# A change to a kernel

A Trainium2 kernel in raw Bass. Each change is traced through the code before it is run; then its result is given, and at the end why.

## The inputs

From the reference program:

~~~python
D_MODEL = 1024
BATCH = 1
SEQ = 256
DEPTH = 2
N_EVEN = (DEPTH + 1) // 2
N_ODD = DEPTH // 2
EPS = 1e-6
GDN_HEADS = D_MODEL // 256
GDN_DK = 128
GDN_DV = 128
GDN_CONV = 4
GDN_CHUNK = 64
SB_HEADS = D_MODEL // 128
SB_DH = 64
SB_BLOCK = 128
RET_HEADS = D_MODEL // 256
RET_DK = 256
RET_DV = 512
RET_CHUNK = 128
ROPE_BASE = 10000.0
FFN_HIDDEN = ((8 * D_MODEL // 3 + 255) // 256) * 256
GDN_QK = GDN_HEADS * GDN_DK
GDN_VW = GDN_HEADS * GDN_DV
SB_W = SB_HEADS * SB_DH
HYB_SPLITS = (GDN_QK, GDN_QK, GDN_VW, GDN_VW, GDN_HEADS, GDN_HEADS, SB_W, SB_W, SB_W)
HYB_IN = sum(HYB_SPLITS)
CONV_CH = 2 * GDN_QK + GDN_VW
MIX_W = GDN_VW + SB_W
RET_QK = RET_HEADS * RET_DK
RET_VW = RET_HEADS * RET_DV
RET_SPLITS = (RET_QK, RET_QK, RET_VW, RET_VW)
RET_IN = sum(RET_SPLITS)
MIX_WIDTH = D_MODEL
LRU_WIDTH = MIX_WIDTH // 2
LRU_BLOCKS = 8
LRU_BLOCK_DIM = LRU_WIDTH // LRU_BLOCKS
CONV_WIDTH = 4
LRU_C = 8.0
N_HEADS = 8
HEAD_DIM = (MIX_WIDTH - LRU_WIDTH) // N_HEADS
def setup_inputs(seed=0):
    out = dict(first_inputs(seed))
    for name, value in second_inputs(seed + 1).items():
        if name != "x":
            out[name + "_2"] = value
    return out
def setup_inputs(seed=0):
    import zlib
    import numpy as np
    out = dict(_drawn_inputs(seed))
    spreads = {}
    factors = {'sb_q_norm': 4.908,
     'sb_k_norm': 5.047,
     'lru_ba_2': 24.877,
     'lru_bx_2': 8.0,
     'cmp_pos_k_2': 33.556,
     'cmpk_b1_2': 50.342,
     'cmpk_b2_2': 64.0,
     'cmp_pos_v_2': 4.536,
     'cmpv_b1_2': 6.725,
     'cmpv_b2_2': 4.46,
     'gn_lru_g_2': 5.456,
     'gn_nsa_g_2': 5.116}
    for name, (base, spread) in spreads.items():
        noise = np.random.default_rng([zlib.crc32(name.encode()), seed]).standard_normal(out[name].shape)
        drawn = base * np.exp(spread * noise) if base else spread * noise
        out[name] = __import__('jax').numpy.asarray(drawn.astype(out[name].dtype))
    for name, factor in factors.items():
        out[name] = (out[name] * factor).astype(out[name].dtype)
    return out
~~~

## The kernel

This version passes the check below. Parts that the changes do not touch are left out, as marked.

~~~python
from contextlib import ExitStack
import numpy as np
import concourse.bass as bass
from concourse import mybir
F32 = mybir.dt.float32
F32R = mybir.dt.float32r
U32 = mybir.dt.uint32
ALU = mybir.AluOpType
AF = mybir.ActivationFunctionType
AX = mybir.AxisListType
P = 128
T = 256
# ... lines 13 to 23 left out
NEXP = 128
MIX_COLS = (12, 15, 0, 1, 2, 3, 13, 14, 8, 9, 10, 11, 4, 5, 6, 7)
UNIT = 1024
# ... lines 27 to 29 left out
def _place(table, items):
    at = 0
    for name, n in items:
        table[name] = (at, n)
        at += n
    return at
N_CST = _place(CST, [
# ... lines 37 to 43 stand in the diff
    [("bin", 16), ("conv", 16), ("convb", 4), ("ba", 4), ("bx", 4), ("lam", 4), ("gnl", 4), ("gnn", 4),
     ("posk", 32), ("posv", 32), ("b1k", 1), ("b2k", 1), ("b1v", 1)]])
# ... lines 46 to 50 left out
class Signal:
    def __init__(self, handle):
        self.handle, self.value, self.at, self.known = handle, 0, {}, False
    def up(self, name=None):
        self.value += 1
        if name is not None:
            self.mark(name)
        return self.handle, 1
# ... lines 59 to 61 left out
        self.at[name] = self.value
# ... lines 63 to 65 left out
    def now(self):
        assert self.value > 0
        return self.handle, self.value
class Trio:
    def __init__(self, name, make):
        self.pe, self.act, self.dve = (Signal(make(f"{name}_{e}")) for e in ("pe", "act", "dve"))
class Quiet:
    def then_inc(self, *a):
        return self
    def call(self, *a, **k):
# ... lines 76 to 82 stand in the diff
    def add(self, strand):
        self.live.append(strand)
    def run(self, steps):
        for _ in range(steps):
            if not self.live:
                return
            g = self.live.pop(0)
# ... lines 90 to 96 left out
        for _ in strand:
# ... lines 98 to 101 left out
def in_turn(*strands):
    strands = list(strands)
    while strands:
        for g in list(strands):
            try:
                next(g)
            except StopIteration:
                strands.remove(g)
                continue
            yield
# ... lines 112 to 117 left out
    def get(self, n, shape=None):
        for s in self.spans:
            if s[1] - s[0] >= n:
                v = self.buf[:, s[0]:s[0] + n]
                s[0] += n
                if shape:
                    names = "abcd"[:len(shape)]
                    v = v.rearrange(f"p ({' '.join(names)}) -> p {' '.join(names)}", **dict(zip(names, shape)))
                return v
        raise MemoryError(f"{n} words: {self.spans}")
# ... lines 128 to 132 left out
def bc(v, shape):
    return v.to_broadcast(list(shape))
def quarter(i):
    return slice(i * 128, (i + 1) * 128)
def heads4(v):
    return v.rearrange("p (h t) -> p h t", h=4)
def program(nc, dr, out):
    ctx = ExitStack()
    def sem(name):
        return ctx.enter_context(nc.semaphore(name))
    at = [nc.sbuf_base + (-nc.sbuf_base) % 32]
    def place(name, words, dt=F32, offset=None):
        if offset is None:
            offset = at[0]
            at[0] += 4 * words + (-4 * words) % 32
        return nc.alloc_sbuf_tensor_at(name, [P, words], dt, offset=offset)[:, :]
    o_g = at[0]
    gmem = place("gmem", 32768)
    hid = place("hid_r", 2 * FM * 256, F32R, o_g).rearrange("p (s k t) -> p s k t", s=2, k=FM)
    oT = place("ot_r", 2 * 16 * 256, F32R, o_g).rearrange("p (s k t) -> p s k t", s=2, k=16)
    alr = place("al_r", 3200, F32R, o_g)
    o_cr = at[0]
    cr = place("cr", 1024, F32R)
    crf = place("crf", 1024, F32, o_cr)
    o_xr = at[0]
# ... lines 158 to 181 stand in the diff
        return gmem[:, 32768 - 1024 * (i + 1):32768 - 1024 * i]
    def col(name, i=0, n=1):
        a = COL[name][0] + i
        return cols[:, a:a + n]
    def row(name, a=0, n=None):
        o, k = ROW[name]
        n = k if n is None else n
        return dr["rows"][o + a:o + a + n].partition_broadcast(P)
    def const(name, n=None):
# ... lines 191 to 197 stand in the diff
    ADDED = (7, 9)
    added = set()
    def add_plain(blocks):
        for m, q in blocks:
            (added if m in ADDED else plain).add(len(units))
            units.append((dr["ada_w"][0, m, q], UNIT))
    add_plain(FIRST)
    units += [(dr["hyb_qkv"][i], UNIT) for i in range(12)]
# ... lines 206 to 218 left out
    for l in range(2):
# ... lines 220 to 223 left out
        w_out2 = dr["w_out2"][l].rearrange("(k p) n -> k p n", p=P)
        for n in range(2):
            for i in range(2):
                scaled[len(units)] = [(512 * k, 512 * k + 512, col(f"gnl{l}", 2 * i + k)) for k in range(2)]
                units.append((dr["w_out2a"][l, n, i], UNIT))
        for k in range(4, 8):
            scaled[len(units)] = [(0, UNIT, col(f"gnn{l}", k - 4))]
# ... lines 231 to 237 stand in the diff
        return scaled.get(j, [(0, units[j][1], None)])
    halved = [j for j in range(NU) if j not in plain | added]
    place_of = {j: k for k, j in enumerate(halved)}
    def halves_of(j):
        n, k = units[j][1], place_of[j] % NSPLIT
# ... lines 243 to 254 left out
    W = Trio("unit", sem)
    X = Trio("main", sem)
    N = Trio("norm", sem)
    C = Trio("conv", sem)
    G = Trio("gdn", sem)
    K = Trio("stick", sem)
    A = Trio("ada", sem)
    R = Trio("ret", sem)
# ... lines 263 to 270 stand in the diff
    start_in, hyb_in, sh_in, rows_in = sem("start_in"), sem("hyb_in"), sem("sh_in"), sem("rows_in")
    col_in, x_in = sem("col_in"), sem("x_in")
    mod_in, nm1_in, ret_in = sem("mod_in"), sem("nm1_in"), sem("ret_in")
# ... lines 274 to 281 stand in the diff
    maskneg, sbmask, negtri, negones = (con[:, i, :] for i in range(4))
    alog, dtb, gdnn, sbq, sbk = M.get(4), M.get(4), M.get(128), M.get(64), M.get(64)
# ... lines 284 to 286 left out
    qkv = [M.get(1024, (4, 256)) for _ in range(3)]
# ... lines 288 to 308 left out
    g_, beta, gcs, gtot, eg, ekd, be = (gb[:, 8 * i:8 * i + 8] for i in range(7))
# ... lines 310 to 312 left out
    M = Room(gmem, [(2 * FM * 256, 32768 - 10240)])
# ... lines 314 to 317 left out
    M = Room(gmem, [(0, 32768 - 10240)])
# ... lines 319 to 329 left out
    rest = M.get(2048)
# ... lines 331 to 337 left out
    M = Room(gmem, [(0, 32768)])
# ... lines 339 to 343 left out
    cmpb = ccon[:, 0:240].rearrange("p (a h c) -> p a h c", a=2, h=8)
    cmpv, rmask = ccon[:, 240:242], ccon[:, 242:246]
# ... lines 346 to 364 left out
    nmx, smx, ivx = M.get(32, (2, 2, 8)), M.get(32, (2, 2, 8)), M.get(32, (2, 2, 8))
    gates = M.get(48, (2, 24))
# ... lines 367 to 381 stand in the diff
    slot = M.get(384, (3, 128))
    big = M.get(2048, (128, 16))
# ... lines 384 to 398 stand in the diff
    gabs = cr[:, 0:128].rearrange("p (s k n) -> p s k n", s=2, k=KD)
    def head(hh):
        return slice(64 * (hh // 4), 64 * (hh // 4) + 64), hh % 4
    lam8, lamt, qb8 = small_v[:, 76:84], small_v[:, 84:116], small_v[:, 116:124]
    rn, rt = small_v[:, 124:128], small_v[:, 128:132]
    BANKS = [(br, a, h0, 4 - 2 * a) for br, a in ((0, 1), (1, 1), (0, 0), (1, 0)) for h0 in range(0, 8, 4 - 2 * a)]
    def bank_of(st):
# ... lines 406 to 418 stand in the diff
    def order(s):
        bg = Weave()
        s["prologue"]()
        s["first_sums"]()
        for i, (m, q) in enumerate(FIRST):
# ... lines 424 to 590 left out
                s["ret_turn"](6 + k)
        bg.finish()
# ... lines 593 to 600 stand in the diff
    def mod_dst(m):
        return mod_rows[m // 2][0][:, 512 * (m % 2):512 * (m % 2) + 512]
# ... lines 603 to 610 left out
    def tensor_program(pe):
        n_unit = [0]
        drained = {}
        def claim(*banks):
            for b in banks:
                if b in drained:
                    pe.wait_ge(*drained.pop(b))
        def mm(o, pairs, first=True, final=True, skip=False):
            for i, (a, b) in enumerate(pairs):
                ins = pe.matmul(o, a, b, start=first and i == 0, stop=final and i == len(pairs) - 1,
                                skip_group_check=skip)
            return ins
# ... lines 623 to 631 left out
        def next_unit():
            j = n_unit[0]
            n_unit[0] += 1
            pe.wait_ge(*W.dve[j])
            return (j, *halves_of(j))
        def col_unit(o, src):
            j, hi, lo = next_unit()
            hi, lo = (v.rearrange("p (k n) -> p k n", k=KD) for v in (hi, lo))
            mm3(o, [(hi[:, k, :], lo[:, k, :], src[:, 0, k, :], src[:, 1, k, :])
                    for k in range(KD)]).then_inc(*W.pe.up(j))
        def wide_unit(b, src):
# ... lines 643 to 648 left out
            ins.then_inc(*W.pe.up(j))
# ... lines 650 to 1139 left out
        def att_scores(l, st):
            br, a, h0, nh, w_, _ = bank_of(st)
# ... lines 1142 to 1161 left out
        def att_values(l, st):
            br, a, h0, nh, _, last = bank_of(st)
# ... lines 1164 to 1196 left out
        def first_half(l, a, units_):
            for k, j, hi, lo in units_:
# ... lines 1199 to 1202 left out
                if a == 0:
                    ins.then_inc(*W.pe.up(j))
# ... lines 1205 to 1238 left out
        def scan(l):
            pe.wait_ge(sub_in[l], 32)
            for p in range(8):
# ... lines 1242 to 1244 left out
                for a in range(2):
                    for c in range(2):
                        ins = mm(bank(b)[:, quarter(2 * a + c)], [(pqT[:, 2 * p + c, quarter(a)], skT[:, c, :])])
                ins.then_inc(*X.pe.up(("ps", l, p)))
                drained[b] = X.act["ps", l, p]
                yield
# ... lines 1251 to 1279 stand in the diff
            col_unit(bank(e % 3)[:, 0:256], xr)
            drained[e % 3] = X.act["gelu", l, e]
        def peer_turn(l):
            claim(0, 1, 2, 3)
        def peer_v(l, e):
            c = e % 2
            if e == NEXP - 2:
                pe.wait_ge(*X.dve["c", l, NEXP - 1])
# ... lines 1288 to 1297 left out
            ins.then_inc(*W.pe.up(j))
# ... lines 1299 to 1301 left out
        order({"prologue": prologue, "first_sums": first_sums, "first_norm": first_norm, "modulate": modulate, "ada_norm": ada_norm, "qkv": qkv_, "conv": conv,
# ... lines 1303 to 1308 left out
               "cmp_values": cmp_values, "lru_gates": lru_gates, "lru_decay": lru_step, "lru_powers": lru_step,
               "lru_input": lru_step, "lru_scan": lru_step, "lru_y": lru_step, "lru_norm": lru_norm,
# ... lines 1311 to 1317 stand in the diff
        def f(o, a, func, **k):
            return act.activation(o, a, func, **k)
        def split(step=1):
            for j in ahead.to_split(step):
# ... lines 1322 to 1325 left out
                if k >= NSPLIT:
                    act.wait_ge(*W.pe[halved[k - NSPLIT]])
# ... lines 1328 to 1331 left out
                if c is None:
                    f(hi[:, a:b], raws[j % NRAW][:, a:b], AF.Copy).then_inc(*W.act.up(j))
                else:
                    f(hi[:, a:b], raws[j % NRAW][:, a:b], AF.Identity, scale=c).then_inc(*W.act.up(j))
# ... lines 1336 to 1340 left out
        def inverse_root(T_, name, v):
            act.wait_ge(*T_.dve[name, "var"])
            f(v, v, AF.Ln).then_inc(*T_.act.up())
            act.wait_ge(*T_.act.now)
            f(v, v, AF.Exp, scale=-0.5).then_inc(*T_.act.up((name, "root")))
        def softplus(T_, name, v, tmp):
# ... lines 1347 to 1349 left out
            f(a, a, AF.Exp, scale=-1.0).then_inc(*T_.act.up((name, "exp")))
            act.wait_ge(*T_.dve[name, "w"])
            f(q, w, AF.Ln).then_inc(*T_.act.up((name, "ln")))
        def hi_of(tag, dst, a, g, b):
            act.wait_ge(*N.pe[tag, "t", a, g])
            f(dst[:, 0, 4 * g:4 * g + 4, quarter(a)], bank(b).rearrange("p (k t) -> p k t", k=4),
              AF.Copy).then_inc(*N.act.up((tag, "hi", a, g)))
# ... lines 1357 to 1491 left out
        def stick():
            sq, sk, _ = sqkv
# ... lines 1494 to 1554 left out
        def ffn_gate(l, m):
            s_ = sg[:, m % 2, 0, :]
# ... lines 1557 to 1613 left out
        def mix_col(l, i):
# ... lines 1615 to 1620 left out
            for j in range(i - 3 if i == 15 else i - 1, i + 1):
                c = MIX_COLS[j]
                src = bank(j // 2 % 2)[:, 256 * (j % 2):256 * (j % 2) + 256]
                bias = col(f"bin{l}", c)
# ... lines 1625 to 1628 left out
                elif c < 12:
                    f(nqT[:, c - 8, :], src, AF.Identity, bias=qb8[:, 4 * l + c - 8:4 * l + c - 7],
                      scale=0.125).then_inc(*X.act.up(("col", l, j)))
# ... lines 1632 to 1637 left out
        def cmp_hidden(l):
            act.wait_ge(*S.pe["h", l])
            for i in range(2):
# ... lines 1641 to 1644 left out
                else:
                    act.wait_ge(*zeroed[l, "hv"])
                    f(hv4[:, :, :, 0:15], bc(h.unsqueeze(2), [64, 2, 4, 15]), AF.Gelu_apprx_tanh,
                      bias=col(f"b1v{l}")[r]).then_inc(*S.act.up(("h", l, 1)))
# ... lines 1649 to 1656 left out
        def lru_decay(l):
            for j, (dst, bias) in enumerate(((ra, "ba"), (ri, "bx"))):
                act.wait_ge(*L.pe["r", l, j])
                for m in range(4):
                    f(dst[:, m, :], PS[:, 4 + 2 * j + m // 2, 256 * (m % 2):256 * (m % 2) + 256], AF.Sigmoid,
                      bias=col(f"{bias}{l}", m)).then_inc(*L.act.up(("r", l, j) if m == 3 else None))
# ... lines 1663 to 1692 left out
        def att_exp(l, st):
            br, a, h0, nh, w_, _ = bank_of(st)
# ... lines 1695 to 1715 left out
        def nsa_turn(l, a):
            act.wait_ge(*S.dve["sum", l, a])
            if a == 0:
                act.wait_ge(*S.act["ss", l, 1])
            f(nscr, onsa[:, a, :], AF.Square, accum_out=rn[:, 2 + a:3 + a]).then_inc(*S.act.up(("ss", l, a)))
# ... lines 1721 to 1739 left out
        def peer_q(l, p, i):
            split()
            if i:
                act.wait_ge(*done())
                f(pqT[:, 2 * p:2 * p + 2, :], bank(p % 4).rearrange("p (m t) -> p m t", m=2),
                  AF.Copy).then_inc(*X.act.up(("pq", l, p)))
        def scan(l):
            for p in range(8):
                act.wait_ge(*X.pe["ps", l, p])
                for a in range(2):
                    f(sc2[a][:, 2 * p:2 * p + 2, :], bank(4 + p % 4)[:, 256 * a:256 * a + 256].rearrange(
                        "p (i k) -> p i k", i=2), AF.Copy).then_inc(*X.act.up(("ps", l, p) if a else None))
# ... lines 1752 to 1754 left out
        def router(l, a):
            for _ in range(16 * a + 2 + 8 + 12):
                yield
            act.wait_ge(*Q.dve["cv", l, a])
            gt = slot[:, 2, :].rearrange("p (h k) -> p h k", h=8)
            f(gt, gt, AF.Exp).then_inc(*Q.act.up(("gate", l, a)))
            yield
# ... lines 1762 to 1815 stand in the diff
            split()
            if e == NEXP - 8:
# ... lines 1818 to 1820 left out
        order({"prologue": prologue, "first_sums": first_sums, "first_norm": first_norm, "modulate": modulate, "ada_norm": ada_norm, "qkv": qkv_, "conv": conv,
# ... lines 1822 to 1828 left out
               "lru_input": lru_input, "lru_scan": lru_scan, "lru_y": lru_y, "lru_norm": lru_norm,
# ... lines 1830 to 1836 stand in the diff
        def ts(o, a, s1, s2, op0, op1=None):
            if op1 is None:
                return dve.tensor_scalar(o, a, s1, None, op0)
            return dve.tensor_scalar(o, a, s1, s2, op0, op1)
        def tt(o, a, b, op):
            return dve.tensor_tensor(o, a, b, op)
        def stt(o, a, s, b, op0, op1):
            return dve.scalar_tensor_tensor(out=o, in0=a, scalar=s, in1=b, op0=op0, op1=op1)
        def own(T_):
            dve.wait_ge(*T_.dve.now)
        def split(step=1):
            for j in ahead.to_split(step):
                hi, lo = halves_of(j)
                if j in whole:
                    dve.wait_ge(raw_in[j % NRAW], 16 * (j // NRAW + 1))
                    dve.wait_ge(*W.pe[halved[place_of[j] - NSPLIT]])
                    dve.tensor_copy(hi, raws[j % NRAW][:, 0:units[j][1]]).then_inc(*W.dve.up())
                    own(W)
                else:
                    dve.wait_ge(*W.act[j])
# ... lines 1857 to 1859 left out
                if c is None:
                    tt(lo[:, a:b], raws[j % NRAW][:, a:b], hi[:, a:b].bitcast(F32), ALU.subtract).then_inc(*W.dve.up(j))
                else:
                    stt(lo[:, a:b], raws[j % NRAW][:, a:b], c, hi[:, a:b].bitcast(F32), ALU.mult,
                        ALU.subtract).then_inc(*W.dve.up(j))
# ... lines 1865 to 1871 left out
        def root(T_, name, v, scale, eps):
            own(T_)
            ts(v, v, scale, eps, ALU.mult, ALU.add).then_inc(*T_.dve.up((name, "var")))
            dve.wait_ge(*T_.act[name, "root"])
            dve.reciprocal(v, v).then_inc(*T_.dve.up((name, "rstd")))
        def inverse_root(T_, name, v, scale, eps):
            own(T_)
            ts(v, v, scale, eps, ALU.mult, ALU.add).then_inc(*T_.dve.up((name, "var")))
            dve.wait_ge(*T_.act[name, "root"])
        def newton(T_, name, y, v, t):
            own(T_)
            dve.tensor_single_scalar(t.bitcast(U32), v.bitcast(U32), 1, ALU.logical_shift_right).then_inc(*T_.dve.up())
            own(T_)
            ts(y.bitcast(U32), t.bitcast(U32), -1.0, float(0x5f3759df), ALU.mult, ALU.add).then_inc(*T_.dve.up())
# ... lines 1886 to 2176 left out
        def stick():
            sq, sk, _ = sqkv
# ... lines 2179 to 2288 left out
        def ffn_product(l, m):
            s_ = sg[:, m % 2]
# ... lines 2291 to 2465 left out
        def att_exp(l, st):
            br, a, h0, nh, w_, _ = bank_of(st)
# ... lines 2468 to 2476 left out
        def att_values(l, st):
            br, a, h0, nh, _, last = bank_of(st)
# ... lines 2479 to 2588 left out
        def router(l, a):
# ... lines 2590 to 2594 left out
            tt(cand[:, :, 0:16], bc(s4[:, :, 0, 0:1], [P, 8, 16]), s4[:, :, 1, :], ALU.add).then_inc(*Q.dve.up())
            tt(cand[:, :, 16:72].rearrange("p h (a b) -> p h a b", a=7), bc(s4[:, :, 0, 1:8].unsqueeze(3), [P, 8, 7, 8]),
               bc(s4[:, :, 1, 0:8].unsqueeze(2), [P, 8, 7, 8]), ALU.add).then_inc(*Q.dve.up())
            yield
            tt(cand[:, :, 72:80], s4[:, :, 0, 8:16], bc(s4[:, :, 1, 0:1], [P, 8, 8]), ALU.add).then_inc(*Q.dve.up())
# ... lines 2600 to 2606 left out
            ts(hi, cf, -8.0, 0.0, ALU.add, ALU.max).then_inc(*Q.dve.up())
            ts(past, cf, -72.0, 0.0, ALU.add, ALU.max).then_inc(*Q.dve.up())
# ... lines 2609 to 2611 left out
            stt(ix, hi, 1.0, hi, ALU.min, ALU.add).then_inc(*Q.dve.up())
            own(Q)
            stt(jx, ix, -8.0, cf, ALU.mult, ALU.add).then_inc(*Q.dve.up())
            tt(hi, hi, past, ALU.add).then_inc(*Q.dve.up())
            own(Q)
            tt(cf, jx, past, ALU.subtract).then_inc(*Q.dve.up())
            f3 = sif.rearrange("p (h c) k -> p h c k", c=2)
            for c, src in ((0, hi), (1, cf)):
# ... lines 2620 to 2623 left out
                for g in range(2):
                    r = slice(64 * g, 64 * g + 64)
                    tt(big[:, r, :], bc(fl[:, r].unsqueeze(2), [P, 64, 16]), bc(i16.unsqueeze(1), [P, 64, 16]),
                       ALU.is_equal).then_inc(*Q.dve.up())
# ... lines 2628 to 2635 left out
                for g in range(2):
                    r = slice(64 * g, 64 * g + 64)
                    dve.tensor_reduce(slot[:, c, r], big[:, r, :], AX.X, ALU.add).then_inc(*Q.dve.up())
                    yield
            gt = slot[:, 2, :].rearrange("p (h k) -> p h k", h=8)
            own(Q)
            tt(gt, cv, bc(cv[:, :, 0:1], [P, 8, 16]), ALU.subtract).then_inc(*Q.dve.up(("cv", l, a)))
            yield
            dve.wait_ge(*Q.act["gate", l, a])
            dve.tensor_reduce(rsm[:, 0:8], gt, AX.X, ALU.add).then_inc(*Q.dve.up())
# ... lines 2646 to 2702 stand in the diff
            halve(l, 0)
            weigh(l, 1)
        def peer_v(l, e):
            if e + 2 < NEXP:
                weigh(l, e + 2)
            if e + 1 < NEXP:
# ... lines 2709 to 2712 left out
        order({"prologue": prologue, "first_sums": first_sums, "first_norm": first_norm, "modulate": modulate, "ada_norm": ada_norm, "qkv": qkv_, "conv": conv,
# ... lines 2714 to 2719 left out
               "cmp_values": cmp_values, "lru_gates": lru_gates, "lru_decay": lru_decay, "lru_powers": lru_powers,
               "lru_input": lru_input, "lru_scan": lru_scan, "lru_y": lru_y, "lru_norm": lru_norm,
# ... lines 2722 to 2728 stand in the diff
        def load():
            j = n_load[0]
            n_load[0] += 1
            if j >= NU:
                return
            if j >= NRAW:
                k = j - NRAW
# ... lines 2736 to 2750 stand in the diff
            for l in range(2):
                if j == base_v[l] - NEXP - 16:
# ... lines 2753 to 2762 stand in the diff
            sp.dma_start(out[128 * a:128 * a + 128, :], x[:, a, :]).then_inc(out_sem, 16)
        sp.wait_ge(out_sem, 32)
    def pool_program(pool):
        def load(dst, src, s):
            pool.dma_start(dst, src).then_inc(s, 16)
        load(cols, dr["cols"], col_in)
        load(cst0, dr["cst"][:, 0:512], start_in)
# ... lines 2770 to 2773 left out
        pool.wait_ge(*W.pe[15])
# ... lines 2775 to 2782 left out
        def aux(part):
            load(top(5 if part == 0 else 8), row("nm1" if part == 0 else "nf1"), nm1_in)
            for n in MOD_PARTS[part]:
                if n - MOD_PARTS[part][0] >= 2:
                    pool.wait_ge(*A.dve["bias", n - 2])
                else:
                    pool.wait_ge(*A.dve["zero", part])
# ... lines 2790 to 2792 left out
                for q in range(4):
                    u = 4 * n + q
                    if u - 4 * MOD_PARTS[part][0] >= NAUX:
                        pool.wait_ge(*A.dve["aux", u - NAUX])
# ... lines 2797 to 2805 left out
        for l in range(2):
# ... lines 2807 to 2815 left out
            pool.memset(kin, 0.0).then_inc(*zeroed.up((l, "kin")))
            pool.memset(lcb[:, :, 0:3], 0.0).then_inc(*zeroed.up())
            pool.memset(cscm, 0.0).then_inc(*zeroed.up((l, "pad")))
            pool.memset(kcT, 0.0).then_inc(*zeroed.up((l, "kc")))
            pool.memset(hvm, 0.0).then_inc(*zeroed.up((l, "hv")))
            load(wab, dr["lru_w"][l].rearrange("m p n -> p m n"), lru_in[l])
            pool.wait_ge(*X.act["col", l, 1])
            pool.wait_ge(*zeroed[l, "hv"])
            for i, (src, pos) in enumerate(((0, "posk"), (3, "posv"))):
                for g in range(2):
                    r = slice(64 * g, 64 * g + 64)
                    k4 = kv[r, src, :].rearrange("p (c l) -> p l c", l=16)
                    for half in range(2):
                        pb = bc(col(f"{pos}{l}", 16 * half, 16)[r].unsqueeze(2), [64, 16, 15])
                        if i + g + half:
                            pool.wait_ge(*kin_made.now)
                        pool.tensor_tensor(kin[r, i, 16 * half:16 * half + 16, 15 * g:15 * g + 15],
                                           k4[:, :, half:half + 15], pb,
                                           ALU.add).then_inc(*kin_made.up(l if i + g + half == 3 else None))
            load(alr[:, 0:3072], const("alibi0", 3072), att_in[l])
            load(ident_r, const("ident"), att_in[l])
# ... lines 2837 to 2846 stand in the diff
            load(l2g, row(f"l2g{l}"), ln2_in[l])
            load(l2b, row(f"l2b{l}"), ln2_in[l])
# ... lines 2849 to 2851 left out
    for s in [zeroed, kin_made] + [e for t in trios for e in (t.pe, t.act, t.dve)]:
        s.value, s.known = 0, True
    with ctx:
        block = ctx.enter_context(nc.Block())
        @block.sync
        def _(eng):
            sync_program(eng)
        @block.scalar
        def _(eng):
            scalar_program(eng)
        @block.vector
        def _(eng):
            vector_program(eng)
        @block.gpsimd
        def _(eng):
            pool_program(eng)
        @block.tensor
        def _(eng):
            tensor_program(eng)
def constants():
    c = np.zeros((P, N_CST), np.float32)
    def put(name, v):
        o, n = CST[name]
        c[:, o:o + n] = np.asarray(v, np.float32).reshape(P, n)
# ... lines 2876 to 2878 left out
    put("iota", np.tile(i, (P, 1)))
# ... lines 2880 to 2913 left out
    put("cmpb", cb)
# ... lines 2915 to 2920 stand in the diff
    return w.reshape(KD, P, n, P).transpose(2, 1, 0, 3).reshape(n, P, KD * P)
# ... lines 2922 to 2924 left out
def arrays_of(inp):
# ... lines 2926 to 2983 left out
    uv = np.empty((2, NEXP, P, 2, 1024), np.float32)
# ... lines 2985 to 3008 left out
def kernel(**inputs):
# ... lines 3010 to 3012 left out
    arrays, dr = {}, {}
    for name, a in arrays_of({k: np.asarray(v) for k, v in inputs.items()}).items():
        arrays[f"in_{name}"] = np.ascontiguousarray(a)
        dr[name] = nc.dram_tensor(f"in_{name}", a.shape, F32, kind="ExternalInput").ap()
# ... lines 3017 to 3020 left out
~~~

## The check

Each version is built for the chip and then run in the instruction-level simulator with its race detector on. The run must end, and the outputs must be finite and agree with the reference within bounds. A version can fail by a data race, a semaphore race, a deadlock, NaN or inf, wrong values, a read of memory that it has not written, or a refusal by the build. The simulator fills memory that was never written with NaN and refuses most reads of bytes that still belong to an earlier tile. The race detector takes semaphore waits and drains, with what follows from them, as order. Queue order serves between TensorE's matmuls and transposes, except in the row-tile case below; on another engine it does not order a compute instruction's write after an earlier compute instruction's read, whatever the distance. It also counts as data races, when nothing orders them, two engines on one PSUM bank and 32-partition quadrant, reads included; two matmuls from different row tiles of one tiling mode into one bank and quadrant; and two Pool instructions in which different Q7 cores both read or both write the same 16 partitions, the cores being counted from each operand's start partition. A wait on an engine's compute instruction covers its earlier compute instructions. Most reads of SBUF or PSUM bytes last written under another tensor's name are refused, padding included.

## Change 1, to the kernel above

~~~diff
--- before.py
+++ after.py
@@ -37,7 +37,7 @@
     ("ident", 128), ("ones", 128), ("iota", 128), ("tri", 128),
     ("maskneg", 128), ("sbmask", 128), ("negtri", 128), ("negones", 128), ("levels", 7 * 128),
     ("cos", 256), ("sin", 256), ("decay", 4 * 256),
-    ("alibi0", 8 * 128), ("alibi1", 8 * 256), ("cmpb", 2 * 8 * 15), ("cmpv", 2), ("rmask", 4), ("iota16", 16),
+    ("alibi0", 8 * 128), ("alibi1", 8 * 256), ("cmpb", 2 * 8 * 15), ("cmpv", 2), ("rmask", 4), ("iota16", 16), ("token", 2),
 ])
 N_COL = _place(COL, [("c", 8), ("hconv", 48)] + [
     (f"{n}{l}", k) for l in range(2) for n, k in
@@ -76,7 +76,7 @@
         return self
     wait_ge = matmul = transpose = activation = memset = tensor_tensor = tensor_scalar = preload_act_table_set = preload_act_table = call
     scalar_tensor_tensor = tensor_copy = reciprocal = tensor_reduce = bn_stats = bn_aggr = call
-    max = max_index = match_replace = tensor_single_scalar = tensor_tensor_scan = dma_start = call
+    max = max_index = match_replace = tensor_single_scalar = tensor_tensor_scan = dma_start = indirect_dma_start = call
 class Weave:
     def __init__(self):
         self.live = []
@@ -158,24 +158,21 @@
     xr = place("xr", 4096, F32R).rearrange("p (s k t) -> p s k t", s=2, k=KD)
     xrf = place("xrf", 4096, F32, o_xr)
     o_x = at[0]
-    xmem, ohr1 = place("xmem", 2048), place("oh_r1", 1024, F32R, o_x + 4096)
+    xmem = place("xmem", 2048)
     wr = place("wr", NSPLIT * 2048, F32R).rearrange("p (i s n) -> p i s n", i=NSPLIT, s=2)
     cst0, cols = place("cst0", 512), place("cols", N_COL)
     small_v = place("small", 144)
-    o_keep = at[0]
-    keepm, keepr = place("keep", 1024), place("keep_r", 1024, F32R, o_keep)
-    o_oh = at[0]
-    ohm, ohr0 = place("oh", 1024), place("oh_r0", 1024, F32R, o_oh)
+    keepm, ohm = place("keep", 1024), place("oh", 1024)
     rawm = place("raw", NRAW * UNIT)
     assert at[0] <= nc.sbuf_usable_end, (at[0], nc.sbuf_usable_end)
     PS = ctx.enter_context(nc.psum_tensor("psum", [P, 8, 512], F32))
     xs = nc.dram_tensor("xs", [P, 2048], F32, kind="Internal").ap()
-    gs = nc.dram_tensor("gs", [NEXP, P, 256], F32, kind="Internal").ap()
+    gts = [nc.dram_tensor(f"gt{l}", [NEXP * P * T, 1], F32, kind="Internal").ap() for l in range(2)]
     x = xmem.rearrange("p (a n) -> p a n", a=2)
     raws = [rawm[:, i * UNIT:(i + 1) * UNIT] for i in range(NRAW)]
     ident, ones, iota, tri = (cst0[:, quarter(i)] for i in range(4))
     cact, epsc = small_v[:, 132:140], small_v[:, 140:141]
-    gmat = gmem.rearrange("p (t e) -> p t e", t=T)
+    gel = gmem.rearrange("p (e t) -> p e t", e=NEXP)
     def bank(i, k=1):
         return PS[:, i, :] if k == 1 else PS[:, i:i + k, :]
     def top(i):
@@ -191,7 +188,6 @@
         o, k = CST[name]
         return dr["cst"][:, o:o + (n or k)]
     units, scaled, plain, whole = [], {}, set(), set()
-    BACK = list(range(NEXP - 4, NEXP)) + list(range(NEXP - 4))
     FIRST = [(m, q) for m in (2, 0, 3, 1) for q in range(4)]
     SECOND = [(m, q) for m in (4, 5) for q in range(4)]
     THIRD = [(m + i, q) for m in (6, 8) for q in range(4) for i in range(2)]
@@ -231,7 +227,7 @@
             units.append((w_out2[k], UNIT))
         units += [(dr["wq"][l, i], UNIT) for i in range(16)]
         units += [(dr["uv"][l][e, :, 0:1024], UNIT) for e in range(NEXP)]
-        units += [(dr["uv"][l][e, :, 1024:2048], UNIT) for e in BACK]
+        units += [(dr["uv"][l][e, :, 1024:2048], UNIT) for e in range(NEXP)]
     NU = len(units)
     base_v = [NU - 3 * NEXP - 43, NU - NEXP]
     def parts_of(j):
@@ -263,8 +259,7 @@
     S = Trio("nsa", sem)
     L = Trio("lru", sem)
     Q = Trio("route", sem)
-    Z = Trio("spread", sem)
-    trios = [W, X, N, C, G, K, A, R, S, L, Q, Z]
+    trios = [W, X, N, C, G, K, A, R, S, L, Q]
     raw_in = [sem(f"raw_in{i}") for i in range(NRAW)]
     aux_in = [sem(f"aux_in{i}") for i in range(NAUX)]
     bias_in = [sem("bias_in0"), sem("bias_in1")]
@@ -274,8 +269,9 @@
     cmp_in, lru_in, att_in, ln1_in, sub_in, ln2_in, xs_out = (
         [sem(f"{n}{l}") for l in range(2)] for n in ("cmp_in", "lru_in", "att_in", "ln1_in", "sub_in", "ln2_in", "xs_out"))
     zeroed, kin_made = Signal(sem("zeroed")), Signal(sem("kin_made"))
-    spilled = [sem(f"spilled{i}") for i in range(8)]
-    back_in = [sem(f"back_in{i}") for i in range(8)]
+    cleared = [[sem(f"cleared{l}{i}") for i in range(2)] for l in range(2)]
+    spread_out = [[sem(f"spread_out{l}{a}") for a in range(2)] for l in range(2)]
+    gate_in = [sem(f"gate_in{i}") for i in range(8)]
     out_sem = sem("out_sem")
     M = Room(gmem, [(0, 32768 - 4096)])
     con = M.get(11 * 128, (11, 128))
@@ -367,15 +363,17 @@
     gate3 = gates.rearrange("p a (h b) -> p a h b", b=3)
     ering, tring = [M.get(512) for _ in range(4)], [M.get(512) for _ in range(4)]
     nscr = M.get(512)
+    clear = M.get(1024)
     assert M.spans[0][0] <= 32768 - 2048
     my = gmem[:, 32768 - 2048:32768].rearrange("p (a n) -> p a n", a=2)
     l1g, l1b = crf, ohm
     M = Room(gmem, [(16384, 32768)])
-    skT, i16 = M.get(256, (2, 128)), M.get(16)
+    skT, i18 = M.get(256, (2, 128)), M.get(18)
+    i16, token = i18[:, 0:16], i18[:, 16:18]
     pqT = gmem[:, 0:4096].rearrange("p (i t) -> p i t", i=16)
     sc2 = [M.get(2048, (16, 128)) for _ in range(2)]
-    keep = keepm.rearrange("p (j t) -> p j t", j=4)
-    gate_hi = keepr[:, 512:768]
+    spot = keepm[:, 0:256].bitcast(U32).rearrange("p (a s) -> p a s", a=2)
+    worth = keepm[:, 256:512].rearrange("p (a s) -> p a s", a=2)
     sv, si, sif = M.get(256, (16, 16)), M.get(256, (16, 16)), M.get(256, (16, 16))
     cand = M.get(640, (8, 80))
     cv, ci = M.get(128, (8, 16)), M.get(256)
@@ -384,15 +382,11 @@
     rsm = M.get(16)
     siu = si.bitcast(U32)
     cu3 = ci[:, 0:128].bitcast(U32).rearrange("p (h k) -> p h k", h=8)
-    oh = [v.rearrange("p (j s n) -> p j s n", j=4, s=2) for v in (ohr0, ohr1)]
-    oha = cr.rearrange("p (i j n) -> p i j n", i=2, j=4)
-    ohaf = crf.rearrange("p (i j n) -> p i j n", i=2, j=4)
-    gel = [xmem[:, i * 256:(i + 1) * 256] for i in range(8)]
-    NGEL = 4
-    def spills(l, e):
-        return spilled[e % 8], 16 * ((16 if e % 8 < 4 else 15) * l + e // 8 + 1)
-    def reloads(l, q):
-        return back_in[q % 8], 16 * ((15 * l + q // 8) if q % 8 < 4 else (16 * l + q // 8 + 1))
+    grow = [xmem[:, i * 256:(i + 1) * 256] for i in range(8)]
+    def gel_of(e):
+        return gel[:, (e + 16) % 64 if e < 64 else e, :]
+    def gates_in(l, e):
+        return gate_in[e % 8], 16 * (16 * l + e // 8 + 1)
     xo = xrf[:, 0:2048].rearrange("p (a n) -> p a n", a=2)
     l2g, l2b = xrf[:, 2048:3072], ohm
     ccr = cr.rearrange("p (i s t) -> p i s t", i=2, s=2)
@@ -406,13 +400,11 @@
         br, a, h0, nh = BANKS[st]
         return br, a, h0, nh, 128 * (a + 1), st + 1 == len(BANKS) or BANKS[st + 1][0:2] != (br, a)
     pick, rest = [1.5, 1.0] * 8, [1.4] + [1.8, 1.0] * 4 + [0.8] + [1.2] * 12 + [0.7, 0.9, 2.0, 0.5]
-    spread_ = [1.7, 0.75] * 34
-    both = [v for i in range(68) for v in spread_[i:i + 1] + (pick + rest)[i:i + 1]]
-    costs = pick[-4:] + rest + both + spread_
+    costs = pick[-4:] + rest + pick + rest
     PACE, done_ = [], 0
     for e in range(NEXP):
         n = 0
-        while done_ + n < len(costs) and sum(costs[:done_ + n]) < sum(costs) * (e + 1) / (NEXP - 4):
+        while done_ + n < len(costs) and sum(costs[:done_ + n]) < sum(costs) * (e + 1) / 56:
             n += 1
         PACE.append(n)
         done_ += n
@@ -593,8 +585,7 @@
     def routing(s, l):
         yield from s["scan"](l)
         yield from s["router"](l, 0)
-        yield from in_turn(s["spread"](l, 0), s["router"](l, 1))
-        yield from s["spread"](l, 1)
+        yield from s["router"](l, 1)
     norms = {"hyb": (hy_h, hy_sh, hy_aa), ("ffn", 0): (ff_h, top(1), top(2)), "ret": (re_h, top(4), top(5)),
              ("ffn", 1): (ff_h, top(7), top(8))}
     mod_rows = [(hy_sh, 0), (hy_aa, 1)] + [(top(i), 2 + i) for i in range(4)]
@@ -1251,29 +1242,7 @@
                 yield
             yield
         def router(l, a):
-            for _ in range(16 * a + 2 + 8 + 12 + 1 + 1 + 1):
-                yield
-            claim(3)
-            pe.wait_ge(*Q.dve["slot", l, a])
-            for j in range(3):
-                ins = pe.transpose(bank(3)[:, quarter(j)], slot[:, j, :], ident)
-            ins.then_inc(*Q.pe.up(("slot", l, a)))
-            drained[3] = Q.dve["keep", l, a]
-            yield
-        def spread(l, a):
-            pe.wait_ge(*Q.dve["keep", l, a])
-            for i in range(34):
-                yield
-                if 0 < i < 33:
-                    g = (i - 1) % 2
-                    claim(4 + 2 * g, 5 + 2 * g)
-                    pe.wait_ge(*Z.dve["oh", l, a, i - 1])
-                    pe.wait_ge(*Z.act["oh", l, a, i - 1])
-                    for j in range(4):
-                        ins = mm(bank(4 + 2 * g + j // 2)[:, 256 * (j % 2):256 * (j % 2) + 256],
-                                 [(oha[:, g, j, :], oh[g][:, j].rearrange("p s n -> p (s n)"))])
-                    ins.then_inc(*Z.pe.up((l, a, i - 1)))
-                    drained[4 + 2 * g] = drained[5 + 2 * g] = Z.dve["g", l, a, i - 1]
+            for _ in range(16 * a + 2 + 8 + 12 + 1 + 1 + 1 + 1):
                 yield
         def peer_u(l, e):
             claim(e % 3)
@@ -1311,7 +1280,7 @@
                "att_scores": att_scores, "att_exp": att_exp, "att_turn": att_turn, "att_values": att_values,
                "mix_out_a": mix_out_a, "mix_sum_a": mix_sum_a, "nsa_turn": nsa_turn, "mix_half": mix_half, "mix_out": mix_out,
                "layer_norm": layer_norm, "peer_start": peer_start, "peer_q": peer_q, "scan": scan,
-               "router": router, "spread": spread, "peer_u": peer_u, "peer_turn": peer_turn, "peer_v": peer_v,
+               "router": router, "peer_u": peer_u, "peer_turn": peer_turn, "peer_v": peer_v,
                "peer_end": peer_end})
     def scalar_program(act):
         ahead = Ahead()
@@ -1762,54 +1731,21 @@
             yield
             yield
             yield
-        def spread(l, a):
-            act.wait_ge(*Q.dve["keep", l, a])
-            for i in range(34):
-                if i < 32:
-                    g = i % 2
-                    if i > 1:
-                        act.wait_ge(*Z.pe[l, a, i - 2])
-                    elif a:
-                        act.wait_ge(*Z.pe[l, 0, 30 + i])
-                    for j in range(4):
-                        tk = 128 * a + 4 * i + j
-                        f(ohaf[:, g, j, :], iota, AF.Square, bias=keep[:, 1, tk:tk + 1]).then_inc(*Z.act.up())
-                    act.wait_ge(*Z.act.now)
-                    f(oha[:, g, :, :], ohaf[:, g, :, :], AF.Relu, scale=-1.0,
-                      bias=1.0).then_inc(*Z.act.up(("oh", l, a, i)))
-                if i > 1:
-                    g, t4 = 4 + 2 * (i % 2), 128 * a + 4 * (i - 2)
-                    act.wait_ge(*Z.pe[l, a, i - 2])
-                    f(gmat[:, t4:t4 + 4, :].rearrange("p (b j) e -> p b j e", b=2),
-                      bank(g, 2).rearrange("p b (j s e) -> p b j s e", j=2, s=2)[:, :, :, 1, :],
-                      AF.Copy).then_inc(*Z.act.up(("g", l, a, i - 2)))
-                yield
-                yield
-        late = []
-        def spill(l):
-            e = late.pop()
-            act.wait_ge(*X.act["gelu", l, e])
-            if e < NEXP - 4:
-                act.dma_start(gs[e], gel[e % NGEL]).then_inc(spilled[e % 8], 16)
         def peer_u(l, e):
             split()
-            if late:
-                spill(l)
             act.wait_ge(*done())
-            if e == 0:
-                act.wait_ge(xs_out[l], 16)
-            if e >= NGEL:
-                act.wait_ge(*spills(l, e - NGEL))
-            f(gel[e % NGEL], bank(e % 3)[:, 0:256], AF.Gelu_apprx_tanh).then_inc(*X.act.up(("gelu", l, e)))
-            late.append(e)
+            if e == 64:
+                act.wait_ge(*Q.dve["spot", l, 1])
+                for i in range(2):
+                    act.wait_ge(cleared[l][i], 16 * 16)
+            f(gel_of(e), bank(e % 3)[:, 0:256], AF.Gelu_apprx_tanh).then_inc(*X.act.up(("gelu", l, e)))
         def peer_turn(l):
-            late.pop()
             halve(l, 0)
         def halve(l, e):
             act.wait_ge(*X.dve["w", l, e])
             if e >= 2:
                 act.wait_ge(*W.pe[base_v[l] + e - 2])
-            f(ccr[:, e % 2, 0, :], gel[e % 8], AF.Copy).then_inc(*X.act.up(("c", l, e)))
+            f(ccr[:, e % 2, 0, :], grow[e % 8], AF.Copy).then_inc(*X.act.up(("c", l, e)))
         def peer_v(l, e):
             if e + 1 < NEXP:
                 halve(l, e + 1)
@@ -1830,7 +1766,7 @@
                "att_scores": att_scores, "att_exp": att_exp, "att_turn": att_turn, "att_values": att_values,
                "mix_out_a": mix_out_a, "mix_sum_a": mix_sum_a, "nsa_turn": nsa_turn, "mix_half": mix_half, "mix_out": mix_out,
                "layer_norm": layer_norm, "peer_start": peer_start, "peer_q": peer_q, "scan": scan,
-               "router": router, "spread": spread, "peer_u": peer_u, "peer_turn": peer_turn, "peer_v": peer_v,
+               "router": router, "peer_u": peer_u, "peer_turn": peer_turn, "peer_v": peer_v,
                "peer_end": peer_end})
     def vector_program(dve):
         ahead = Ahead()
@@ -2646,57 +2582,24 @@
             own(Q)
             dve.reciprocal(rsm[:, 8:16], rsm[:, 0:8]).then_inc(*Q.dve.up())
             own(Q)
-            tt(gt, gt, bc(rsm[:, 8:16].unsqueeze(2), [P, 8, 16]), ALU.mult).then_inc(*Q.dve.up())
+            tt(worth[:, a, :].rearrange("p (h k) -> p h k", h=8), gt, bc(rsm[:, 8:16].unsqueeze(2), [P, 8, 16]),
+               ALU.mult).then_inc(*Q.dve.up())
+            ts(slot[:, 1, :], slot[:, 1, :], 256.0, token[:, a:a + 1], ALU.mult, ALU.add).then_inc(*Q.dve.up())
             own(Q)
-            ts(slot[:, 1, :], slot[:, 1, :], -1.0, None, ALU.mult).then_inc(*Q.dve.up(("slot", l, a)))
-            yield
-            yield
-            dve.wait_ge(*Q.pe["slot", l, a])
-            dve.tensor_copy(keep[:, 0:2, quarter(a)],
-                            bank(3)[:, 0:256].rearrange("p (j t) -> p j t", j=2)).then_inc(*Q.dve.up())
-            dve.tensor_copy(gate_hi[:, quarter(a)], bank(3)[:, 256:384]).then_inc(*Q.dve.up())
-            own(Q)
-            tt(keep[:, 3, quarter(a)], bank(3)[:, 256:384], gate_hi[:, quarter(a)].bitcast(F32),
-               ALU.subtract).then_inc(*Q.dve.up(("keep", l, a)))
-            yield
-        def spread(l, a):
-            dve.wait_ge(*Q.dve["keep", l, a])
-            for i in range(34):
-                if i < 32:
-                    g = i % 2
-                    if i > 1:
-                        dve.wait_ge(*Z.pe[l, a, i - 2])
-                    elif a:
-                        dve.wait_ge(*Z.pe[l, 0, 30 + i])
-                    elif g:
-                        dve.wait_ge(xs_out[l], 16)
-                    for j in range(4):
-                        tk = slice(128 * a + 4 * i + j, 128 * a + 4 * i + j + 1)
-                        for s_, half in enumerate((gate_hi.bitcast(F32), keep[:, 3, :])):
-                            ts(oh[g][:, j, s_, :], iota, keep[:, 0, tk], half[:, tk], ALU.is_equal,
-                               ALU.mult).then_inc(*Z.dve.up(("oh", l, a, i) if j == 3 and s_ else None))
-                yield
-                if i > 1:
-                    t4 = 128 * a + 4 * (i - 2)
-                    g = 4 + 2 * (i % 2)
-                    dve.wait_ge(*Z.act["g", l, a, i - 2])
-                    d = gmat[:, t4:t4 + 4, :].rearrange("p (b j) e -> p b j e", b=2)
-                    tt(d, d, bank(g, 2).rearrange("p b (j s e) -> p b j s e", j=2, s=2)[:, :, :, 0, :],
-                       ALU.add).then_inc(*Z.dve.up(("g", l, a, i - 2)))
-                yield
+            stt(spot[:, a, :], slot[:, 0, :], 32768.0, slot[:, 1, :], ALU.mult,
+                ALU.add).then_inc(*Q.dve.up(("spot", l, a)))
+            yield
+            yield
+            yield
         def peer_u(l, e):
             split()
         def weigh(l, e):
-            if e < 4:
-                dve.wait_ge(*X.act["gelu", l, BACK[e]])
-            else:
-                dve.wait_ge(*reloads(l, e))
-            if e == 0:
-                own(Z)
-            tt(gel[e % 8], gel[e % 8], gmat[:, :, BACK[e]], ALU.mult).then_inc(*X.dve.up(("w", l, e)))
+            dve.wait_ge(*X.act["gelu", l, e])
+            dve.wait_ge(*gates_in(l, e))
+            tt(grow[e % 8], gel_of(e), grow[e % 8], ALU.mult).then_inc(*X.dve.up(("w", l, e)))
         def halve(l, e):
             dve.wait_ge(*X.act["c", l, e])
-            tt(ccr[:, e % 2, 1, :], gel[e % 8], ccr[:, e % 2, 0, :].bitcast(F32),
+            tt(ccr[:, e % 2, 1, :], grow[e % 8], ccr[:, e % 2, 0, :].bitcast(F32),
                ALU.subtract).then_inc(*X.dve.up(("c", l, e)))
         def peer_turn(l):
             weigh(l, 0)
@@ -2722,7 +2625,7 @@
                "att_scores": att_scores, "att_exp": att_exp, "att_turn": att_turn, "att_values": att_values,
                "mix_out_a": mix_out_a, "mix_sum_a": mix_sum_a, "nsa_turn": nsa_turn, "mix_half": mix_half, "mix_out": mix_out,
                "layer_norm": layer_norm, "peer_start": peer_start, "peer_q": peer_q, "scan": scan,
-               "router": router, "spread": spread, "peer_u": peer_u, "peer_turn": peer_turn, "peer_v": peer_v,
+               "router": router, "peer_u": peer_u, "peer_turn": peer_turn, "peer_v": peer_v,
                "peer_end": peer_end})
     def sync_program(sp):
         n_load = [0]
@@ -2736,15 +2639,17 @@
                 sp.wait_ge(*(X.dve["used", k] if k in added else (W.pe if k in plain else W.dve)[k]))
             src, n = units[j]
             sp.dma_start(raws[j % NRAW][:, 0:n], src).then_inc(raw_in[j % NRAW], 16)
-        def reload(l, e):
+        def gates(l, e):
             if e >= NEXP:
                 return
-            if e == 4:
-                sp.wait_ge(*Z.dve["g", l, 1, 31])
+            if e == 0:
+                sp.wait_ge(xs_out[l], 16)
+                for a in range(2):
+                    sp.wait_ge(spread_out[l][a], 16 * 128)
             if e >= 8:
                 sp.wait_ge(*X.dve["c", l, e - 8])
-            sp.wait_ge(*spills(l, BACK[e]))
-            sp.dma_start(gel[e % 8], gs[BACK[e]]).then_inc(back_in[e % 8], 16)
+            sp.dma_start(grow[e % 8], gts[l][e * P * T:(e + 1) * P * T].rearrange(
+                "(p t) n -> p (t n)", p=P)).then_inc(gate_in[e % 8], 16)
         for j in range(NRAW):
             load()
         for j in range(NU):
@@ -2753,10 +2658,10 @@
                     sp.wait_ge(*N.dve[("l1", l), "x", 1])
                     sp.dma_start(xs, xmem).then_inc(xs_out[l], 16)
                 if j == base_v[l] - 1:
-                    for e in range(4, 8):
-                        reload(l, e)
+                    for e in range(8):
+                        gates(l, e)
                 if base_v[l] < j < base_v[l] + NEXP:
-                    reload(l, j - base_v[l] + 7)
+                    gates(l, j - base_v[l] + 7)
             load()
         for a in range(2):
             sp.wait_ge(*N.dve[("l2", 1), "x", a])
@@ -2837,10 +2742,26 @@
             load(btok, row(f"btok{l}"), att_in[l])
             load(l1g, row(f"l1g{l}"), ln1_in[l])
             load(l1b, row(f"l1b{l}"), ln1_in[l])
+            pool.wait_ge(*kin_made[l])
+            pool.memset(clear, 0.0).then_inc(*zeroed.up((l, "clear")))
+            pool.wait_ge(*zeroed[l, "clear"])
+            for k in range(32):
+                if k > 1:
+                    pool.wait_ge(cleared[l][k % 2], 16 * (k // 2))
+                load(gts[l].rearrange("(p w) n -> p (w n)", p=P)[:, 1024 * k:1024 * k + 1024], clear, cleared[l][k % 2])
             pool.wait_ge(*N.dve[("l1", l), "x", 1])
             load(skT, dr["subk"][l].rearrange("c p k -> p c k"), sub_in[l])
-            load(i16, const("iota16"), sub_in[l])
-            pool.wait_ge(*Z.dve["g", l, 1, 31])
+            load(i18, const("iota16", 18), sub_in[l])
+            for i in range(2):
+                pool.wait_ge(cleared[l][i], 16 * 16)
+            for a in range(2):
+                pool.wait_ge(*Q.dve["spot", l, a])
+                for k in range(128):
+                    if k and k % 16 == 0:
+                        pool.wait_ge(spread_out[l][a], 16 * k)
+                    pool.indirect_dma_start(gts[l], bass.IndirectOffsetOnAxis(ap=spot[:, a, k:k + 1], axis=0),
+                                            worth[:, a, k:k + 1], None,
+                                            compute_op=ALU.add).then_inc(spread_out[l][a], 16)
             pool.wait_ge(*W.pe[base_v[l] - 1])
             pool.wait_ge(xs_out[l], 16)
             load(xrf[:, 0:2048], xs, ln2_in[l])
@@ -2915,6 +2836,7 @@
     put("cmpv", cv)
     put("rmask", i[:, None] // 32 == np.arange(4)[None, :])
     put("iota16", np.tile(np.arange(16), (P, 1)))
+    put("token", i[:, None] + 128 * np.arange(2)[None, :])
     return c
 def col_units(w):
     n = w.shape[1] // P
~~~

### Trace

1. Hunks in order.
- CST gains `("token", 2)` after `iota16`; `Quiet` gains `indirect_dma_start`.
- The `oh_r1`, `keep_r` and `oh_r0` overlays go. DRAM `gs` becomes `gts[l]`, shape `[4194304, 1]`. `gmat` becomes `gel`, 128 slots of 256 words over all of `gmem`.
- `BACK` and the trio `Z` go.
- `spilled` and `back_in` go; `cleared`, `spread_out` and `gate_in` arrive.
- `clear` (1024 words) joins the attention room. `i18` holds iota16 and token. `spot` and `worth` lie in `keepm`, `grow` in `xmem`.
- Pacing is 72 costs over 56 trips. `spread` leaves every engine, with the bank 3 transpose and banks 4 to 7.
- ACT's gelu writes `gel_of(e)`. DVE makes `worth`, `spot` and `weigh`. SP loads gates. Pool clears, then scatters with add.

2. Is the scattered address the same matrix as before? The old product had stationary `oha` (one at `slot[:,1]`) and moving `oh` (gate at `slot[:,0]`), so `gmat[p=slot1, t, e=slot0]`. The new address is `slot0*32768 + slot1*256 + token`, and SP reads `gts[l][e*P*T:...]` as `(p t)`, which is e*32768 + p*256 + t. They are equal. The largest, 127*32768 + 127*256 + 255 = 4194303, is below 2^24 and inside the tensor. The Trainium skill's VectorE page gives fp32 compute exact below 2^24, so the U32 output is exact.

3. Is `token` loaded? CST puts it straight after `iota16`, `const("iota16", 18)` takes both, and `i18` has 18 words. `put("token", i[:, None] + 128 * np.arange(2)[None, :])` is [128, 2], column a being p+128a. The DMA keeps its place as second of two on `sub_in`, so 32 still covers it. DVE's wait stands in left-out lines, but its `i16` read already needs this DMA.

4. DVE order. `worth` and the scaling of `slot[:,1]` follow `own(Q)`. Another `own(Q)` precedes `stt(spot...)`. The mark `("spot", l, a)` is the last increment, so it covers `worth` as well. `worth` and `spot` use disjoint words of `keepm` (0:256 and 256:512). The scalar `token[:, a:a+1]` is an fp32 [P, 1] operand, which is legal.

5. Clearing. `(p w)` gives 32768 words per partition; k=0..31 times 1024 covers them. k=2 waits `cleared[l][0]`>=16, k=3 `cleared[l][1]`>=16, k=31 `cleared[l][1]`>=240. Each semaphore ends at 256 = 16*16, and one DMA at most is in flight per semaphore. The memset follows `kin_made[l]`, and the DMAs wait `zeroed[l, "clear"]`. Both totals are waited before the first scatter, and no element of `gts` remains unwritten.

6. Can two adding DMAs meet on one word? The skill's DMA page says an overlapping accumulate loses additions and that indices within one DMA must be unique. Within one DMA the 128 partitions are 128 tokens, so addresses differ. For one token, k=0..15 are the picks of head 0. Candidates are pairs (0, 0..15), (1..7, 0..7), (8..15, 0), all distinct. Heads may repeat an expert, and `if k and k % 16 == 0: pool.wait_ge(spread_out[l][a], 16 * k)` separates them: 256 at k=16, 1792 at k=112, each the exact total issued. a=0 and a=1 name different tokens. No actual word collides. A detector taking the whole `gts[l]` as each scatter's destination would report these sixteen; nothing printed settles that, so it stays a risk.

7. Step counts. `rest` is 1+8+1+12+4 = 26. PE's router yields 22+4 = 26 for a=0; ACT 22+1+3 = 26; DVE keeps three yields at the end. a=1 adds 16. Costs total 4+26+42 = 72 and the pace reaches the full sum at e=55. Every routing step therefore precedes `peer_u(64)`.

8. Does gelu overwrite live data? e=0 goes to slot 16 (word 4096), e=47 to slot 63, e=48..63 to slots 0..15, which are `pqT`. By then ACT has passed `X.pe["ps", l, 7]`, so PE has finished with `pqT`. e=64 goes to word 16384, over `skT`, `sc2` and the routing buffers; ACT waits `Q.dve["spot", l, 1]`, the last DVE reader, and both `cleared` totals. ACT's own exp on `slot` is ordered through the DVE chain. The gelu at e=0 waits for PE work on `xr`, which comes after the layer norm and thus after attention.

9. Where is `clear` while its DMAs read it? The room has one span, so `clear` comes last and ends by 30720. Routing takes 274+4096+768+640+384+16+384+2048 = 8610 words, reaching about 25000. A `clear` under that would be overwritten by the `skT` load or the scores before the `cleared` waits. The preceding sizes are left out, so its start and the assertion cannot be formed.

10. `grow` in `xmem`: `gates(l, 0)` waits `xs_out[l]` and both `spread_out` at 2048. The scatters follow the scan, which follows the normed x transposes. e=8 waits `X.dve["c", l, 0]`, after ACT's and DVE's reads of `grow[0]`. `gate_in[e%8]` targets are 16 at e=0, 32 at e=8, 256 at e=120; layer 1 starts at 272. The next increment is issued only after the prior wait has been met.

11. Deadlock? SP stops at j=`base_v[l]-1` until the scatters land. Those need routing, over by `peer_u(55)`, whose units are already loaded. Pool's clears need only `kin_made`. ACT at e=64 waits on DVE and Pool work that needs no later ACT step. No cycle appears.

12. Removed waits: `xs_out` in DVE and ACT guarded `xmem`, now guarded by SP. PE's claims on banks 3 to 7 went with their use. `peer_v` units and `weigh` both run in natural order, so dropping `BACK` is consistent. PSUM is not touched by the scatter.

13. Indirect form: destination offset 0, U32 index [128, 1], source [128, 1] fp32, add, issued from Pool. The skill's DMA page ties accumulation to that engine.

14. Weighing: no certain fault is found. The riskiest access is the adding scatter into `gts`, closed by the wait at every sixteenth k if addresses are compared as executed. Next is the unseen start of `clear`. The forecast is a pass, with a data race the main alternative.

Verdict before the run: it passes the check (chance of passing: 69 in 100).

### Result

The version passed the check. It also gave the right result on a Trainium2 chip.

## Why change 1 passed

A near version failed with a semaphore race:

~~~text
SemaphoreRace: Pool (I-13421) waits for semaphore $168 cleared0 >= 16, which can be met by Pool (I-13418) (incremented it to 16) and also by Pool (I-13419) (incremented it to 32): on hardware the wait may pass after either.
~~~

From that version to this one:

~~~diff
--- before.py
+++ after.py
@@ -270,5 +270,5 @@
         [sem(f"{n}{l}") for l in range(2)] for n in ("cmp_in", "lru_in", "att_in", "ln1_in", "sub_in", "ln2_in", "xs_out"))
     zeroed, kin_made = Signal(sem("zeroed")), Signal(sem("kin_made"))
-    cleared = [sem(f"cleared{l}") for l in range(2)]
+    cleared = [[sem(f"cleared{l}{i}") for i in range(2)] for l in range(2)]
     spread_out = [[sem(f"spread_out{l}{a}") for a in range(2)] for l in range(2)]
     gate_in = [sem(f"gate_in{i}") for i in range(8)]
@@ -1737,5 +1737,6 @@
             if e == 64:
                 act.wait_ge(*Q.dve["spot", l, 1])
-                act.wait_ge(cleared[l], 16 * 32)
+                for i in range(2):
+                    act.wait_ge(cleared[l][i], 16 * 16)
             f(gel_of(e), bank(e % 3)[:, 0:256], AF.Gelu_apprx_tanh).then_inc(*X.act.up(("gelu", l, e)))
         def peer_turn(l):
@@ -2747,10 +2748,11 @@
             for k in range(32):
                 if k > 1:
-                    pool.wait_ge(cleared[l], 16 * (k - 1))
-                load(gts[l].rearrange("(p w) n -> p (w n)", p=P)[:, 1024 * k:1024 * k + 1024], clear, cleared[l])
+                    pool.wait_ge(cleared[l][k % 2], 16 * (k // 2))
+                load(gts[l].rearrange("(p w) n -> p (w n)", p=P)[:, 1024 * k:1024 * k + 1024], clear, cleared[l][k % 2])
             pool.wait_ge(*N.dve[("l1", l), "x", 1])
             load(skT, dr["subk"][l].rearrange("c p k -> p c k"), sub_in[l])
             load(i18, const("iota16", 18), sub_in[l])
-            pool.wait_ge(cleared[l], 16 * 32)
+            for i in range(2):
+                pool.wait_ge(cleared[l][i], 16 * 16)
             for a in range(2):
                 pool.wait_ge(*Q.dve["spot", l, a])
~~~

The place most open to breaking was the clearing loop: 32 DMAs with two in flight. The passing loop gives each in-flight DMA its own count: `pool.wait_ge(cleared[l][k % 2], 16 * (k // 2))` precedes the load that increments `cleared[l][k % 2]`. At k=2 it asks 16 of a semaphore that only k=0 has incremented. At k=31 it asks 240, all that was issued there. Each semaphore ends at 256, which ACT and Pool both await.

The near version put both DMAs on one semaphore. At k=2 it waited for `16 * (k - 1)` = 16 with k=0 and k=1 issued. The message says this: `cleared0 >= 16` can be met by I-13418 or by I-13419, most likely those two loads. The rule is in the message. The Trainium skill's DMA page supports it: two DMAs in flight on one semaphore can fill the count with increments from both.

The adding scatters hold because 16 picks of one head name distinct experts, partitions name distinct tokens, and `pool.wait_ge(spread_out[l][a], 16 * k)` at every sixteenth k asks for the whole issued total before the next head.

The trace in hindsight. The forecast was right. Step 5 decided the point the near run tests: "one DMA at most is in flight per semaphore", with 16, 240 and 256 recounted correctly. Steps 6 and 10 do the same for `spread_out` and `gate_in`.

Step 6 left open whether the detector takes all of `gts[l]` as each scatter's destination; no race was reported for the sixteen in flight. Step 9 rested on left-out sizes for the start of `clear`. The passing check reported neither a failed assertion nor a race there, but the exact address stays unprinted. Step 3 left DVE's wait for `i18` unseen; the check reported no fault there either.

To carry over. When a change keeps several DMAs in flight, check that each wait counts every increment issued so far on that semaphore, except those ordered after the increments it counts, or give each in-flight slot its own semaphore. For adding scatters, also check that those in flight together name distinct words.
